# Reordering the input-projection tile stream so that the v and g blocks run ahead of the gate batches, with the matching ScalarE and VectorE program order

A Trainium2 kernel in raw Bass, reviewed for correctness before it was run.

## The reference

~~~python
import jax
import jax.numpy as jnp
from jax import lax
import numpy as np
D_MODEL = 1024
BATCH = 1
SEQ = 128
DEPTH = 1
DEC_BATCH = 1
DEC_SEQ = 256
PAST_LEN = 128
GRID_W = 64
D_CONV = D_MODEL
D_RNN = D_MODEL
N_RNN_HEADS = 8
RNN_HEAD_DIM = D_RNN // N_RNN_HEADS
CONV_MIX_W = 3
CONV_MIX_LEFT = 1
RNN_CONV_W = 4
RNN_CONV_LEFT = 2
RG_C = 8.0
N_GROUPS = 4
EXPERTS_PER_GROUP = 8
N_EXPERTS = N_GROUPS * EXPERTS_PER_GROUP
TOP_K = 2
D_EXPERT = 512
EPS = 1e-6
D_IN = 3 * D_CONV + 2 * D_RNN + 2 * D_MODEL
IN_SPLITS = (D_CONV, 2 * D_CONV, 3 * D_CONV, 3 * D_CONV + D_RNN, 3 * D_CONV + 2 * D_RNN,
             3 * D_CONV + 2 * D_RNN + D_MODEL)
F32 = jnp.float32
kernel_name = 'hybrid_conv_rglru_hmoe_diffusion_step'
def rmsnorm(x, g):
    xf = x.astype(F32)
    y = xf * lax.rsqrt(jnp.mean(xf * xf, axis=-1, keepdims=True) + EPS)
    return (y * g.astype(F32)).astype(x.dtype)
def dwconv(x, w, left):
    k_w = w.shape[0]
    n_pos = x.shape[1]
    xp = jnp.pad(x, ((0, 0), (left, k_w - 1 - left), (0, 0)))
    y = xp[:, 0:n_pos] * w[0]
    for k in range(1, k_w):
        y = y + xp[:, k:k + n_pos] * w[k]
    return y
def conv_over_tokens(x, w, left, on_grid):
    if on_grid:
        b, n, ch = x.shape
        rows = n // GRID_W
        return dwconv(x.reshape(b * rows, GRID_W, ch), w, left).reshape(b, n, ch)
    return dwconv(x, w, left)
def linear_scan(a, u, h0, reverse):
    first = -1 if reverse else 0
    u = u.at[:, first].add(a[:, first] * h0)
    def combine(l, r):
        a_l, u_l = l
        a_r, u_r = r
        return a_l * a_r, a_r * u_l + u_r
    _, h = lax.associative_scan(combine, (a, u), axis=1, reverse=reverse)
    return h
def rg_lru(xc, h0, w_a, b_a, w_x, b_x, lam, reverse):
    bsz, n, _ = xc.shape
    xh = xc.reshape(bsz, n, N_RNN_HEADS, RNN_HEAD_DIM)
    r = jax.nn.sigmoid(jnp.einsum('bnhi,hij->bnhj', xh, w_a).reshape(bsz, n, D_RNN) + b_a).astype(F32)
    i = jax.nn.sigmoid(jnp.einsum('bnhi,hij->bnhj', xh, w_x).reshape(bsz, n, D_RNN) + b_x).astype(F32)
    log_a = -RG_C * r * jax.nn.softplus(-lam.astype(F32))
    a = jnp.exp(log_a)
    u = jnp.sqrt(-jnp.expm1(2.0 * log_a)) * (i * xc.astype(F32))
    h = linear_scan(a, u, h0.astype(F32), reverse)
    h_last = h[:, 0] if reverse else h[:, -1]
    return h, h_last
def token_mixer(h, h0, on_grid, p):
    u = h @ p['w_in']
    b_c, c_c, v_c, x_r, g_r, m_a, m_b = jnp.split(u, IN_SPLITS, axis=-1)
    y_a = (b_c * conv_over_tokens(c_c * v_c, p['conv_w'], CONV_MIX_LEFT, on_grid)) @ p['w_conv_out']
    x_c = conv_over_tokens(x_r, p['rnn_conv_w'], RNN_CONV_LEFT, False) + p['rnn_conv_b']
    h_f, last_f = rg_lru(x_c, h0[:, 0], p['w_gate_a'][0], p['b_gate_a'][0], p['w_gate_x'][0],
                         p['b_gate_x'][0], p['lam'][0], False)
    h_b, last_b = rg_lru(x_c, h0[:, 1], p['w_gate_a'][1], p['b_gate_a'][1], p['w_gate_x'][1],
                         p['b_gate_x'][1], p['lam'][1], True)
    y_b = ((h_f + h_b).astype(h.dtype) * jax.nn.gelu(g_r)) @ p['w_rnn_out']
    merged = jax.nn.sigmoid(m_a) * y_a + jax.nn.sigmoid(m_b) * y_b
    return merged @ p['w_o'], jnp.stack([last_f, last_b], axis=1)
def hier_moe(h, p):
    bsz, n, d = h.shape
    t = h.reshape(bsz * n, d)
    lg = (t @ p['w_router_group'] + p['b_router_group']).astype(F32)
    pg = jax.nn.softmax(lg, axis=-1)
    grp = jnp.argmax(lg, axis=-1)
    p_grp = jnp.take_along_axis(pg, grp[:, None], axis=-1)
    le = (t @ p['w_router_expert'] + p['b_router_expert']).astype(F32)
    le = le.reshape(-1, N_GROUPS, EXPERTS_PER_GROUP)
    le_g = jnp.take_along_axis(le, grp[:, None, None], axis=1)[:, 0]
    pe = jax.nn.softmax(le_g, axis=-1)
    top_p, top_i = lax.top_k(pe, TOP_K)
    wts = p_grp * top_p / jnp.sum(top_p, axis=-1, keepdims=True)
    ids = grp[:, None] * EXPERTS_PER_GROUP + top_i
    gates = jnp.sum(jax.nn.one_hot(ids, N_EXPERTS, dtype=F32) * wts[..., None], axis=1).astype(t.dtype)
    y = jnp.zeros_like(t)
    for e in range(N_EXPERTS):
        z = jax.nn.silu(t @ p['w1'][e]) * (t @ p['w3'][e])
        y = y + gates[:, e:e + 1] * (z @ p['w2'][e])
    return y.reshape(bsz, n, d)
def layer(x, cond, h0, on_grid, p):
    mod = (jax.nn.silu(cond) @ p['w_ada'] + p['b_ada'])[:, None, :]
    sh1, sc1, g1, sh2, sc2, g2 = jnp.split(mod, 6, axis=-1)
    h = rmsnorm(x, p['g_norm1']) * (1 + sc1) + sh1
    mix, h_last = token_mixer(h, h0, on_grid, p)
    x = x + g1 * mix
    h = rmsnorm(x, p['g_norm2']) * (1 + sc2) + sh2
    x = x + g2 * hier_moe(h, p)
    return x, h_last
def setup_inputs(seed: int = 0) -> dict:
    key = jax.random.key(seed)
    ks = jax.random.split(key, 32)
    nrm = jax.random.normal
    s_d = D_MODEL ** -0.5
    a0 = jax.random.uniform(ks[14], (DEPTH, 2, D_RNN), F32, minval=0.9, maxval=0.999)
    s = a0 ** (1.0 / RG_C)
    lam = jnp.log(s) - jnp.log1p(-s)
    return {
        'x_prompt': nrm(ks[0], (BATCH, SEQ, D_MODEL), F32),
        'x_sample': nrm(ks[1], (DEC_BATCH, DEC_SEQ, D_MODEL), F32),
        'state_rnn': 0.5 * nrm(ks[2], (DEC_BATCH, DEPTH, 2, D_RNN), F32),
        'c': nrm(ks[3], (DEC_BATCH, D_MODEL), F32),
        'c_ctx': nrm(ks[4], (D_MODEL,), F32),
        'w_ada': s_d * nrm(ks[5], (DEPTH, D_MODEL, 6 * D_MODEL), F32),
        'b_ada': 0.02 * nrm(ks[6], (DEPTH, 6 * D_MODEL), F32),
        'g_norm1': 1.0 + 0.02 * nrm(ks[7], (DEPTH, D_MODEL), F32),
        'g_norm2': 1.0 + 0.02 * nrm(ks[8], (DEPTH, D_MODEL), F32),
        'w_in': s_d * nrm(ks[9], (DEPTH, D_MODEL, D_IN), F32),
        'conv_w': (CONV_MIX_W ** -0.5) * nrm(ks[10], (DEPTH, CONV_MIX_W, D_CONV), F32),
        'w_conv_out': (D_CONV ** -0.5) * nrm(ks[11], (DEPTH, D_CONV, D_MODEL), F32),
        'rnn_conv_w': (RNN_CONV_W ** -0.5) * nrm(ks[12], (DEPTH, RNN_CONV_W, D_RNN), F32),
        'rnn_conv_b': 0.02 * nrm(ks[13], (DEPTH, D_RNN), F32),
        'w_gate_a': (RNN_HEAD_DIM ** -0.5) * nrm(ks[15], (DEPTH, 2, N_RNN_HEADS, RNN_HEAD_DIM, RNN_HEAD_DIM), F32),
        'b_gate_a': 0.02 * nrm(ks[16], (DEPTH, 2, D_RNN), F32),
        'w_gate_x': (RNN_HEAD_DIM ** -0.5) * nrm(ks[17], (DEPTH, 2, N_RNN_HEADS, RNN_HEAD_DIM, RNN_HEAD_DIM), F32),
        'b_gate_x': 0.02 * nrm(ks[18], (DEPTH, 2, D_RNN), F32),
        'lam': lam,
        'w_rnn_out': (D_RNN ** -0.5) * nrm(ks[19], (DEPTH, D_RNN, D_MODEL), F32),
        'w_o': s_d * nrm(ks[20], (DEPTH, D_MODEL, D_MODEL), F32),
        'w_router_group': s_d * nrm(ks[21], (DEPTH, D_MODEL, N_GROUPS), F32),
        'b_router_group': 0.01 * nrm(ks[22], (DEPTH, N_GROUPS), F32),
        'w_router_expert': s_d * nrm(ks[23], (DEPTH, D_MODEL, N_EXPERTS), F32),
        'b_router_expert': 0.01 * nrm(ks[24], (DEPTH, N_EXPERTS), F32),
        'w1': s_d * nrm(ks[25], (DEPTH, N_EXPERTS, D_MODEL, D_EXPERT), F32),
        'w3': s_d * nrm(ks[26], (DEPTH, N_EXPERTS, D_MODEL, D_EXPERT), F32),
        'w2': (D_EXPERT ** -0.5) * nrm(ks[27], (DEPTH, N_EXPERTS, D_EXPERT, D_MODEL), F32),
        'g_final': 1.0 + 0.02 * nrm(ks[28], (D_MODEL,), F32),
    }
def reference(x_prompt, x_sample, state_rnn, c, c_ctx, w_ada, b_ada, g_norm1, g_norm2, w_in,
              conv_w, w_conv_out, rnn_conv_w, rnn_conv_b, w_gate_a, b_gate_a, w_gate_x, b_gate_x,
              lam, w_rnn_out, w_o, w_router_group, b_router_group, w_router_expert,
              b_router_expert, w1, w3, w2, g_final):
    layers = [dict(w_ada=w_ada[l], b_ada=b_ada[l], g_norm1=g_norm1[l], g_norm2=g_norm2[l],
                   w_in=w_in[l], conv_w=conv_w[l], w_conv_out=w_conv_out[l],
                   rnn_conv_w=rnn_conv_w[l], rnn_conv_b=rnn_conv_b[l], w_gate_a=w_gate_a[l],
                   b_gate_a=b_gate_a[l], w_gate_x=w_gate_x[l], b_gate_x=b_gate_x[l], lam=lam[l],
                   w_rnn_out=w_rnn_out[l], w_o=w_o[l], w_router_group=w_router_group[l],
                   b_router_group=b_router_group[l], w_router_expert=w_router_expert[l],
                   b_router_expert=b_router_expert[l], w1=w1[l], w3=w3[l], w2=w2[l])
              for l in range(DEPTH)]
    cond_ctx = c_ctx[None, :]
    h0_ctx = jnp.zeros((x_prompt.shape[0], 2, D_RNN), F32)
    xp = x_prompt
    finals = []
    for l in range(DEPTH):
        xp, h_last = layer(xp, cond_ctx, h0_ctx, False, layers[l])
        finals.append(h_last)
    state_rnn_new = jnp.stack(finals, axis=1).astype(x_prompt.dtype)
    y_prompt = rmsnorm(xp, g_final)
    xs = x_sample
    for l in range(DEPTH):
        xs, _ = layer(xs, c, state_rnn[:, l], True, layers[l])
    y_sample = rmsnorm(xs, g_final)
    return (y_prompt, y_sample, state_rnn_new)
_drawn_inputs = setup_inputs
def setup_inputs(seed=0):
    import zlib
    import numpy as np
    out = dict(_drawn_inputs(seed))
    spreads = {}
    factors = {'b_gate_a': 21.615,
     'b_gate_x': 6.456,
     'b_router_group': 4.497,
     'b_router_expert': 6.658,
     'g_norm2': 3.017}
    for name, (base, spread) in spreads.items():
        noise = np.random.default_rng([zlib.crc32(name.encode()), seed]).standard_normal(out[name].shape)
        drawn = base * np.exp(spread * noise) if base else spread * noise
        out[name] = jnp.asarray(drawn.astype(out[name].dtype))
    for name, factor in factors.items():
        out[name] = (out[name] * factor).astype(out[name].dtype)
    return out
~~~

## The kernel before

This version passed the check below.

Parts that the change does not touch are left out, as marked.

~~~python
from contextlib import ExitStack
import concourse.bass as bass
from concourse import mybir
F32 = mybir.dt.float32
F32R = mybir.dt.float32r
U32 = mybir.dt.uint32
I32 = mybir.dt.int32
ALU = mybir.AluOpType
ACT = mybir.ActivationFunctionType
AX_X = mybir.AxisListType.X
P = 128
EPS = 1e-6
RG_C = 8.0
GRID_W = 64
def layer_program(nc, x_prompt, x_sample, state_rnn, c, c_ctx, w_ada, b_ada, g_norm1, g_norm2, w_in,
                  conv_w, w_conv_out, rnn_conv_w, rnn_conv_b, w_gate_a, b_gate_a, w_gate_x, b_gate_x,
                  lam, w_rnn_out, w_o, w_router_group, b_router_group, w_router_expert,
                  b_router_expert, w1, w3, w2, g_final, y_prompt, y_sample, state_new):
    D = w_o.shape[1]
    NP_TOK = x_prompt.shape[1]
    NS_TOK = x_sample.shape[1]
    T = NP_TOK + NS_TOK
    TT = T // P
    KD = D // P
    NG = w_router_group.shape[2]
    NE = w_router_expert.shape[2]
    EG = NE // NG
    FE = w1.shape[3]
    JF = FE // P
    assert NP_TOK == P and D == 1024 and FE == 512 and NS_TOK % GRID_W == 0
    CW = 512
    CT = CW // P
    SLOTS = 4
    MSLOTS = 8
    LAP = 8
    SUBS = 3
    QUART = KD * CW // 4
    BANKS = 8
    GAP = 3
    S0 = NP_TOK + GAP
    TG = S0 + NS_TOK
    ROWS = NS_TOK // GRID_W
    CG = 1 + NP_TOK + 1 + ROWS * (GRID_W + 1)
    CAP = 64
    OB = 4
    OC = (T - CAP) // OB
    OT = OB * OC
    assert CAP + OT == T
    UNUSED = 2048
    assert UNUSED >= 4 * T
    BADA, CCTX, CSMP, GN1, GN2, STF, STB = 0, 48, 56, 64, 72, 80, 88
    CVW, RCW, RCB, BGA, BGX, LAM, NPAR = 96, 120, 152, 160, 176, 192, 208
    NPA = 96
    h2_dram = nc.dram_tensor("h2_rows", [T, D], F32).ap()
    oy_dram = nc.dram_tensor("overflow_rows", [NE * OT, D], F32).ap()
    mod_dram = nc.dram_tensor("modulation_rows", [2 * 4 * KD, P], F32).ap()
    ada_v = w_ada[0].rearrange("(k p) n -> p k n", p=P)
    win_v = w_in[0].rearrange("(k p) n -> p k n", p=P)
    wco_v = w_conv_out[0].rearrange("(k p) n -> p k n", p=P)
    wro_v = w_rnn_out[0].rearrange("(k p) n -> p k n", p=P)
    wo_v = w_o[0].rearrange("(k p) n -> p k n", p=P)
    w1_v = w1[0].rearrange("e (p k) n -> e p (k n)", p=P)
    w3_v = w3[0].rearrange("e (p k) n -> e p (k n)", p=P)
    w2_v = w2[0].rearrange("e (j p) n -> e p j n", p=P)
    w2c_v = w2[0].rearrange("e (p j) n -> e p (j n)", p=P)
    U_COL = {"b": 0, "c": D, "v": 2 * D, "xr": 3 * D, "g": 4 * D, "ma": 5 * D, "mb": 6 * D}
    stream, chunks = [], []
    def add_chunk(kind, half):
        chunks.append((kind, half))
        for m in range(CT):
            stream.append((kind, CT * half + m))
    def add_gates(b):
        for h in (2 * b, 2 * b + 1):
            for d in range(2):
                for x in range(2):
                    stream.append(("gate", h, d, x))
    WO_ON = [("wo", 0, 0), ("wo", 0, 1), ("x1T", 0, 0), ("x1T", 0, 1), ("wo", 1, 0), ("route", 0), ("wo", 1, 1),
             ("rank", 0), ("x1T", 1, 0), ("x1T", 1, 1), ("wo", 2, 0), ("route", 1), ("x1T", 2, 0), ("wo", 2, 1),
             ("rank", 1), ("x1T", 2, 1), ("route", 2), ("rank", 2), ("count",), ("x0",), ("list",)]
    assert TT == 3
    W_IN = [("xr", 0), 0, ("xr", 1), ("c", 0), 1, ("v", 0), ("b", 0), 2, ("g", 0), ("c", 1), 3, ("v", 1),
            ("b", 1), ("g", 1), ("ma", 0), ("ma", 1), ("mb", 0), ("mb", 1)]
    START = [("par", 0), ("par", 1), ("adaR", 0), ("xT", 0), ("xT", 1), ("xT", 2), ("xT", 3), ("adaR", 1),
             ("adaC", 0), ("xT", 4), ("xT", 5), ("xT", 6), ("xT", 7), ("adaR", 2), ("adaC", 1),
             ("adaC", 2), ("adaR", 3), ("adaC", 3)]
    stream += START
    chunks += [("ada", j) for j in range(4)]
    ADA_AFTER = {("v", 0): 4, ("b", 0): 5, ("g", 0): 6, ("c", 1): 7, ("v", 1): 8, ("b", 1): 9, ("g", 1): 10,
                 ("ma", 0): 11}
    for item in W_IN:
        if isinstance(item, int):
            add_gates(item)
        else:
            add_chunk(*item)
            if item in ADA_AFTER:
                j = ADA_AFTER[item]
                if j > 4:
                    stream.append(("adaC", j - 1))
                chunks.append(("ada", j))
                stream.append(("adaR", j))
    stream += [("adaC", 11)]
    add_chunk("yb", 0)
    stream += [("modT",), ("rc",)]
    add_chunk("yb", 1)
    add_chunk("ya", 0)
    add_chunk("ya", 1)
    stream += [("state",)]
    NSPLIT = len(chunks)
    chunks += [("wo", 0), ("wo", 1)]
    stream += WO_ON
    N_OF = {s: n for n, s in enumerate(stream)}
    C_OF = {s: n for n, s in enumerate(chunks)}
    SPLIT = [n for n in range(NSPLIT) if chunks[n][0] != "ada"]
    NQ = 4 * len(SPLIT)
    N1 = len(chunks)
    PAIRS = NE // 2
    assert len(N_OF) == len(stream) and N1 % SLOTS == 0 and NQ % SUBS == 0
    with ExitStack() as ctx:
        def sb(name, shape, dt=F32):
            return ctx.enter_context(nc.sbuf_tensor(name, shape, dt))
        def sem(name):
            return ctx.enter_context(nc.semaphore(name))
        CHUNK = 4 * KD * CW
        HALF = P // 2
        assert CAP == HALF
        TROWS = 80
        XW, ZW = KD * HALF, JF * HALF
        MHL = 4 * (XW + ZW)
        sizes = {"ring": SLOTS * CHUNK, "gw": CHUNK, "cp": 4 * 2 * 4 * CG, "ra": max(CHUNK + MHL, 8 * KD * T),
                 "xcy": 4 * KD * TG, "hg": 4 * KD * T, "xrp": 4 * 2 * (TG + 3), "lru": 4 * 4 * 4 * TG,
                 "sub": SUBS * 2 * 4 * QUART}
        sizes = {name: -(-size // 32) * 32 for name, size in sizes.items()}
        arena = sb("arena", [P, sum(sizes.values()) // 4])
        base, at = {}, nc.sbuf_base - sum(sizes.values())
        for name, size in sizes.items():
            base[name] = at
            at += size
        def over(name, region, shape, dt=F32, offset=0):
            return nc.alloc_sbuf_tensor_at(name, shape, dt, offset=base[region] + offset)
        ring = over("ring", "ring", [P, SLOTS, KD * CW])
        gate_w = over("gate_w", "gw", [P, KD * CW])
        cp = over("cp", "cp", [P, 2 * 4 * CG])
        h_hl = over("h_hl", "ra", [P, 2, KD, T], F32R)
        mod_sb = over("mod_sb", "gw", [P, 3, 2, D])
        x_T = over("x_T", "ra", [P, KD, HALF])
        zT_buf = over("zT_buf", "ra", [P, ZW], offset=4 * XW)
        slot5 = over("slot5", "ra", [P, KD * CW], offset=MHL)
        hs_hl = over("hs_hl", "gw", [P, 2, KD, T], F32R)
        assert 4 * 2 * KD * T <= sizes["ra"] and 8 * KD * T <= sizes["gw"] + sizes["cp"]
        xcy = over("xcy", "xcy", [P, KD * TG])
        hg = over("hg", "hg", [P, KD * T])
        lru = over("lru", "lru", [P, 4 * 4 * TG])
        xrp = over("xrp", "xrp", [P, 2, TG + 3])
        subs = over("subs", "sub", [P, SUBS, 2, QUART], F32R)
        slot6 = over("slot6", "lru", [P, KD * CW], offset=4 * KD * T)
        slot7 = over("slot7", "lru", [P, KD * CW], offset=4 * KD * T + CHUNK)
        row_junk = over("row_junk", "lru", [P, D], offset=4 * KD * T + 2 * CHUNK)
        assert 4 * KD * T + 2 * CHUNK + 4 * D <= sizes["lru"] + sizes["sub"]
        oh = sb("oh", [P, 2 * TT * 2 * NE + TT * NE + TT * 2 * 2 * CAP])
        pT = sb("pT", [P, NPAR])
        ident = sb("ident", [P, P])
        ones = sb("ones", [P, P])
        before = sb("before", [P, P])
        iota = sb("iota", [P, T])
        tok = sb("tok", [P, 2, TT])
        cvec = sb("cvec", [P, KD, 32])
        assert TT * CAP <= 32 * KD
        selc = sb("selc", [P, 2])
        mod = sb("mod", [P, 2 * KD, 2])
        mod2 = sb("mod2", [P, 2, 4, KD])
        A1 = sb("A1", [P, KD, 2])
# ... lines 172 to 193 left out
        bank = [ctx.enter_context(nc.psum_tensor(f"bank{i}", [P, 512], F32)) for i in range(BANKS)]
# ... lines 195 to 218 left out
        SA = lru[:, 0:KD * T].rearrange("p (k t) -> p k t", k=KD)
        SB = lru[:, KD * T:2 * KD * T].rearrange("p (k t) -> p k t", k=KD)
# ... lines 221 to 228 left out
        ABUF = 4
# ... lines 230 to 242 left out
        LAST_SPREAD = (3, 5, 0, 1, 7, 2)
# ... lines 244 to 419 left out
        SPREAD = (3, 5, 7)
        FIRST_T = (4, 5)
# ... lines 422 to 424 left out
        IN_RING = (0, 1, 5, 6)
        ZT_BANK = (6, 0)
# ... lines 427 to 653 left out
        def _(eng):
# ... lines 655 to 750 left out
            spare = N_OF[("adaR", 2)] % BANKS
            assert spare == N_OF[("xr", SUBS)] % BANKS
            for name, number in START:
                if (name, number) == ("adaC", 3):
# ... lines 755 to 758 left out
            constants(spare, 4)
            for n, item in enumerate(W_IN):
                if isinstance(item, int):
                    if item == 0:
# ... lines 763 to 1038 left out
        def _(eng):
# ... lines 1040 to 1049 left out
            def feed(last_q):
                while fed[0] <= min(last_q, NQ - 1):
# ... lines 1052 to 1057 left out
                    fed[0] += 1
            def ada_copy(j):
                ps, free = tile(("adaR", j))
                if j < 4:
# ... lines 1062 to 1067 left out
                eng.activation(dst, ps[:, :], ACT.Copy).then_inc(free, 1)
            def feed_behind(kind, k):
                feed(quarter_of(kind, k) + SUBS)
            def rows_of(dst, src, sem_):
# ... lines 1072 to 1094 left out
            for name, number in START[2:]:
                if name == "xT":
                    ps, free = tile(("xT", number))
                    eng.activation(xTr[:, number, :], ps[:, 0:T], ACT.Copy).then_inc(free, 1)
                elif name == "adaR":
                    ada_copy(number)
            for k in range(KD):
                eng.wait_ge(h_whole, k + 1)
                eng.activation(h_hl[:, 0, k, :], xTr[:, k, :], ACT.Copy).then_inc(act_hi, 1)
                if 1 <= k <= SUBS:
                    feed(k - 1)
            eng.wait_ge(pads_zero, 2)
            def copy_xr(h):
                ps, free = tile(("xr", h))
                if h >= 2:
                    eng.wait_ge(xc_ready, h - 1)
                eng.activation(xrp[:, h % 2, 2:2 + NP_TOK], ps[:, 0:NP_TOK], ACT.Copy)
                eng.activation(xrp[:, h % 2, 2 + S0:2 + TG], ps[:, NP_TOK:T], ACT.Copy)\
                    .then_inc(free, 1)
                feed_behind("xr", h)
            def gate_sigmoids(b):
                if b >= 1:
                    eng.wait_ge(batch_done, b)
                for h in (2 * b, 2 * b + 1):
                    for d in range(2):
                        for x, (dst, bias) in enumerate(((r_b, BGA), (i_b, BGX))):
                            ps, free = tile(("gate", h, d, x))
                            col = bias + d * KD + h
                            eng.activation(dst[:, d, h % 2, :], ps[:, 0:TG], ACT.Sigmoid,
                                           bias=pT[:, col:col + 1]).then_inc(free, 1)
            def gate_exps(b):
                for h in (2 * b, 2 * b + 1):
                    for d in range(2):
                        for x in range(2):
                            n = N_OF[("gate", h, d, x)]
                            eng.wait_ge(bank_free[n % BANKS], n // BANKS + 1)
                if b == 0:
                    eng.wait_ge(rate_ready, 1)
                for h in (2 * b, 2 * b + 1):
                    for d in range(2):
                        col = d * KD + h
                        eng.activation(a_b[:, d, h % 2, :], r_b[:, d, h % 2, :], ACT.Exp,
                                       scale=rate[:, 0, col:col + 1]).then_inc(exp_done, 1)
                for h in (2 * b, 2 * b + 1):
                    for d in range(2):
                        col = d * KD + h
                        eng.activation(r_b[:, d, h % 2, :], r_b[:, d, h % 2, :], ACT.Tanh,
                                       scale=rate[:, 1, col:col + 1]).then_inc(exp_done, 1)
            def gate_roots(b):
                eng.wait_ge(q_ready, b + 1)
                eng.activation(r_f, r_f, ACT.Sqrt).then_inc(root_done, 1)
            def copy_c(half):
                for m in range(CT):
                    ps, free = tile(("c", CT * half + m))
                    if half:
                        eng.wait_ge(conv_done, m + 1)
                    eng.activation(cpad[:, m, 1:1 + NP_TOK], ps[:, 0:NP_TOK], ACT.Copy)
                    eng.activation(cpad[:, m, 2 + NP_TOK:].rearrange("p (r q) -> p r q", r=ROWS)[:, :, 0:GRID_W],
                                   ps[:, NP_TOK:T].rearrange("p (r q) -> p r q", r=ROWS), ACT.Copy)\
                        .then_inc(free, 1)
                    feed_behind("c", CT * half + m)
                if half:
                    ada_copy(7)
            def gelus(half):
                for m in range(CT):
                    k = CT * half + m
                    ps, free = tile(("g", k))
                    if k >= 2:
                        eng.wait_ge(hg_ready, k - 1)
                    else:
                        eng.wait_ge(xc_ready, KD)
                    eng.activation(gtmp[:, k % 2, :], ps[:, 0:T], ACT.Gelu_apprx_tanh).then_inc(free, 1)
                    feed_behind("g", k)
                ada_copy(6 if half == 0 else 10)
            def follow(kind, half):
                for m in range(CT):
                    feed_behind(kind, CT * half + m)
            copy_xr(0)
            copy_xr(1)
            then(eng.activation(sp[:, 0, :], pT[:, LAM:NPAR], ACT.Abs))
            eng.activation(sp[:, 1, :], sp[:, 0, :], ACT.Exp, scale=-1.0).then_inc(lam_exp, 1)
            copy_xr(2)
            copy_xr(3)
            gate_sigmoids(0)
            gate_exps(0)
            copy_xr(4)
            copy_xr(5)
            gate_roots(0)
            copy_xr(6)
            copy_xr(7)
            copy_c(0)
            gate_sigmoids(1)
            gate_exps(1)
            feed_behind("v", 0)
            gate_roots(1)
            follow("v", 0)
            ada_copy(4)
            follow("b", 0)
            ada_copy(5)
            gate_sigmoids(2)
            gate_exps(2)
            feed_behind("g", 0)
            gate_roots(2)
            gelus(0)
            copy_c(1)
            gate_sigmoids(3)
            gate_exps(3)
            feed_behind("v", 4)
            gate_roots(3)
            follow("v", 1)
            ada_copy(8)
            follow("b", 1)
            ada_copy(9)
            gelus(1)
            eng.wait_ge(batch_done, 4)
            for kind, dst in (("ma", SA), ("mb", SB)):
                for k in range(KD):
                    ps, free = tile((kind, k))
                    eng.activation(dst[:, k, :], ps[:, 0:T], ACT.Sigmoid).then_inc(free, 1)
                    feed_behind(kind, k)
                    if kind == "ma" and k == CT - 1:
                        ada_copy(11)
                    if kind == "mb":
                        eng.wait_ge(hg_ready, KD)
                        eng.activation(hs_hl[:, 0, k, :], hs[:, k, :], ACT.Copy).then_inc(act_hi, 1)
            eng.wait_ge(hs_split, KD)
            rows_of(x_rows[:, 0, :], x_prompt[0], x_again)
            rows_of(x_rows[:, 1:TT, :], x_sample[0].rearrange("(t p) d -> p t d", p=P), x_again)
            for k in range(KD):
                feed_behind("yb", k)
                if k == CT - 1:
                    ps, free = tile(("modT",))
                    eng.activation(mod_rows, ps[0:2 * 4 * KD, 0:P], ACT.Copy).then_inc(free, 1)
                    wait_read(eng, ("modT",))
                    eng.dma_start(mod_dram[:, :], mod_rows).then_inc(mod_out, 16)
                if k == 2:
                    for kk in range(KD):
                        wait_read(eng, ("b", kk))
                        eng.activation(h_hl[:, 0, kk, :], ya_in[:, kk, :], ACT.Copy).then_inc(act_hi, 1)
            follow("ya", 0)
            follow("ya", 1)
            wait_tile(eng, ("yb", KD - 1))
            ps, free = tile(("state",))
            eng.activation(st_sb, ps[0:16, 0:P], ACT.Copy).then_inc(free, 1)
            wait_read(eng, ("state",))
            eng.dma_start(state_new[0, 0].rearrange("d (k p) -> (d k) p", p=P), st_sb)\
                .then_inc(state_out, 16)
            def x1_copy(t, half):
                ps, free = tile(("x1T", t, half))
                if half == 0 and t >= 1:
                    wait_tile(eng, ("route", t - 1))
                eng.activation(x1T[:, 4 * half:4 * half + 4, :].rearrange("p k t -> p (k t)"),
                               ps[:, :], ACT.Copy).then_inc(free, 1)
            def square(t):
                eng.wait_ge(x1_ready, 2 * t + 2)
                eng.activation(row_junk[:, :], x_rows[:, t, :], ACT.Square, accum_out=stat[:, 1, 0, t:t + 1])\
                    .then_inc(ssq_ready, 1)
            def root(t):
                eng.wait_ge(mean_ready, t + 2)
                eng.activation(stat[:, 1, 2, t:t + 1], stat[:, 1, 1, t:t + 1], ACT.Sqrt)\
                    .then_inc(rms_ready, 1)
            def store(t):
                eng.wait_ge(h2_ready, t + 1)
                eng.dma_start(h2_dram[t * P:(t + 1) * P, :], h2[:, t % 2, :]).then_inc(h2_out[t], 16)
            def top_exps(t):
                eng.wait_ge(tops_ready, t + 1)
                eng.activation(rt[:, t, 0:NG], lg[:, t, 0:NG], ACT.Exp, bias=rt[:, t, 32:33],
                               accum_out=rt[:, t, 33:34])
                eng.activation(rt[:, t, 34:35], rt[:, t, 35:36], ACT.Exp).then_inc(texp_ready, 1)
            square(0)
            root(0)
            x1_copy(0, 0)
            x1_copy(0, 1)
            square(1)
            root(1)
            store(0)
            x1_copy(1, 0)
            x1_copy(1, 1)
            store(1)
            x1_copy(2, 0)
            square(2)
            x1_copy(2, 1)
            root(2)
            store(2)
            ps, _ = tile(("x0",))
            eng.wait_ge(h2_out[1], 16)
            eng.activation(xg[0:CAP, 1, 0:CW], ps[0:HALF, :], ACT.Copy).then_inc(x0_copied, 1)
            eng.wait_ge(xg_used, 1)
            eng.activation(x_T[:, 0:4, :], bank[FIRST_T[0]][:, :].rearrange("p (m t) -> p m t", m=4)[:, :, 0:HALF], ACT.Copy)\
                .then_inc(xT_a, 1)
            for t in range(TT):
                top_exps(t)
            def rows_copy(e):
                eng.wait_ge(xg_used, e + 1)
                eng.activation(x_T[:, 0:4, :], bank[0][:, :].rearrange("p (m t) -> p m t", m=4)[:, :, 0:HALF], ACT.Copy)\
                    .then_inc(xT_a, 1)
            def zT_copy(e):
                for h in range(2):
                    blocks = slice(h * JF // 2, (h + 1) * JF // 2)
                    eng.wait_ge(zT_done, e * 2 + h + 1)
                    eng.activation(zT_buf[:, :].rearrange("p (j t) -> p j t", j=JF)[:, blocks, :],
# ... lines 1296 to 1358 left out
        def _(eng):
# ... lines 1360 to 1434 left out
            def conv_rnn(h):
                wait_read(eng, ("xr", h))
                src = xrp[:, h % 2, :]
                then(eng.tensor_scalar(xc[:, h, :], src[:, 0:TG], pT[:, RCW + h:RCW + h + 1],
# ... lines 1439 to 1447 left out
            def decay_rates():
# ... lines 1449 to 1459 left out
                then(eng.tensor_scalar(sp[:, 5, :], pT[:, LAM:NPAR], -1.0, 0.0, ALU.mult, ALU.max))
                then(eng.scalar_tensor_tensor(out=sp[:, 5, :], in0=sp[:, 4, :], scalar=2.0,
                                              in1=sp[:, 5, :], op0=ALU.mult, op1=ALU.add))
                eng.tensor_scalar(rate[:, 0, :], sp[:, 5, :], -RG_C, None, ALU.mult)
                eng.tensor_scalar(rate[:, 1, :], sp[:, 5, :], RG_C, None, ALU.mult).then_inc(rate_ready, 1)
            def gate_inputs(b):
                for h in (2 * b, 2 * b + 1):
                    for d in range(2):
                        n = N_OF[("gate", h, d, 1)]
                        eng.wait_ge(bank_free[n % BANKS], n // BANKS + 1)
                eng.wait_ge(xc_ready, 2 * b + 2)
                for d in range(2):
                    eng.tensor_tensor(i_b[:, d, :, :], i_b[:, d, :, :], xc[:, 2 * b:2 * b + 2, :], ALU.mult)
                eng.wait_ge(exp_done, 8 * (b + 1))
                then(eng.tensor_tensor(q_f, a_f, a_f, ALU.mult))
                eng.scalar_tensor_tensor(out=r_f, in0=q_f, scalar=1.0, in1=r_f, op0=ALU.add,
                                         op1=ALU.mult).then_inc(q_ready, 1)
            def scans(b):
                eng.wait_ge(root_done, b + 1)
                then(eng.tensor_tensor(i_f, i_f, r_f, ALU.mult))
                eng.memset(a_b[:, :, :, NP_TOK:S0], 0.0)
                then(eng.memset(i_b[:, :, :, NP_TOK:S0], 0.0))
                then(eng.tensor_copy(i_b[:, 0, :, S0 - 1], pT[:, STF + 2 * b:STF + 2 * b + 2]))
                for hh in range(2):
                    h = 2 * b + hh
                    eng.tensor_tensor_scan(r_b[:, 0, hh, :], a_b[:, 0, hh, :], i_b[:, 0, hh, :], 0.0,
                                           ALU.mult, ALU.add)
                    last = eng.tensor_tensor_scan(r_b[:, 1, hh, ::-1], a_b[:, 1, hh, ::-1],
                                                  i_b[:, 1, hh, ::-1], pT[:, STB + h:STB + h + 1],
                                                  ALU.mult, ALU.add)
                then(last)
                for a, z0, n in ((0, 0, NP_TOK), (NP_TOK, S0, NS_TOK)):
                    eng.tensor_tensor(hs[:, 2 * b:2 * b + 2, a:a + n], r_b[:, 0, :, z0:z0 + n],
                                      r_b[:, 1, :, z0:z0 + n], ALU.add)
                eng.tensor_copy(stc[:, 2 * b:2 * b + 2], r_b[:, 0, :, NP_TOK - 1])
                eng.tensor_copy(stc[:, KD + 2 * b:KD + 2 * b + 2], r_b[:, 1, :, 0]).then_inc(batch_done, 1)
            def conv_grid(half):
                for m in range(CT):
                    k = CT * half + m
                    n = N_OF[("c", k)]
                    eng.wait_ge(bank_free[n % BANKS], n // BANKS + 1)
                    ps, free = tile(("v", k))
                    src = cpad[:, m, :]
                    grid = src[:, 2 + NP_TOK:].rearrange("p (r q) -> p r q", r=ROWS)[:, :, 0:GRID_W]
                    eng.tensor_tensor(src[:, 1:1 + NP_TOK], ps[:, 0:NP_TOK], src[:, 1:1 + NP_TOK], ALU.mult)
                    eng.tensor_tensor(grid, ps[:, NP_TOK:T].rearrange("p (r q) -> p r q", r=ROWS), grid,
                                      ALU.mult).then_inc(free, 1)
                    eng.wait_ge(free, N_OF[("v", k)] // BANKS + 1)
                    if half:
                        wait_read(eng, ("b", m))
                    dst = ycv[:, m, 0:CG - 2]
                    then(eng.tensor_scalar(dst, src[:, 0:CG - 2], pT[:, CVW + k:CVW + k + 1], None, ALU.mult))
                    for tap in range(1, 3):
                        col = CVW + tap * KD + k
                        ins = eng.scalar_tensor_tensor(out=dst, in0=src[:, tap:tap + CG - 2],
                                                       scalar=pT[:, col:col + 1], in1=dst,
                                                       op0=ALU.mult, op1=ALU.add)
                        if tap < 2:
                            then(ins)
                    ins.then_inc(conv_done, 1)
            def times_b(half):
                for m in range(CT):
                    k = CT * half + m
                    eng.wait_ge(conv_done, k + 1)
                    ps, free = tile(("b", k))
                    y = ycv[:, m, :]
                    eng.tensor_tensor(ya_in[:, k, 0:NP_TOK], ps[:, 0:NP_TOK], y[:, 0:NP_TOK], ALU.mult)
                    eng.tensor_tensor(
                        ya_in[:, k, NP_TOK:T].rearrange("p (r q) -> p r q", r=ROWS),
                        ps[:, NP_TOK:T].rearrange("p (r q) -> p r q", r=ROWS),
                        y[:, 1 + NP_TOK:1 + NP_TOK + ROWS * (GRID_W + 1)]
                        .rearrange("p (r q) -> p r q", r=ROWS)[:, :, 0:GRID_W], ALU.mult)\
                        .then_inc(free, 1)
            def times_gelu(half):
                for m in range(CT):
                    k = CT * half + m
                    n = N_OF[("g", k)]
                    eng.wait_ge(bank_free[n % BANKS], n // BANKS + 1)
                    eng.wait_ge(batch_done, k // 2 + 1)
                    eng.tensor_tensor(hs[:, k, :], hs[:, k, :], gtmp[:, k % 2, :], ALU.mult)\
                        .then_inc(hg_ready, 1)
            conv_rnn(0)
            conv_rnn(1)
            decay_rates()
            conv_rnn(2)
            conv_rnn(3)
            gate_inputs(0)
            for h in range(4, KD):
                conv_rnn(h)
            scans(0)
            gate_inputs(1)
            conv_grid(0)
            scans(1)
            times_b(0)
            ada_columns(4)
            gate_inputs(2)
            times_gelu(0)
            ada_columns(5)
            scans(2)
            ada_columns(6)
            gate_inputs(3)
            conv_grid(1)
            scans(3)
            ada_columns(7)
            times_b(1)
            ada_columns(8)
            ada_columns(9)
            norm2_gain()
            times_gelu(1)
            ada_columns(10)
            for k in range(KD):
                eng.wait_ge(hg_ready, k + 1)
                split_lo(hs_hl, hs, k, KD + k + 1, hs_split)
            ada_columns(11)
            eng.wait_ge(router_in, 32)
            eng.wait_ge(gain_ready, 2)
            for cnd in range(2):
                eng.tensor_tensor(wr_gain[:, cnd, :, :], wr[:, :, :],
                                  mod2[:, cnd, 2, :].unsqueeze(2).to_broadcast([P, KD, NG + NE]), ALU.mult)\
                    .then_inc(wr_ready, 1)
            def router_constants():
                ps, free = tile(("rc",))
                eng.wait_ge(bias_in, 32)
                for cnd in range(2):
                    last = eng.tensor_tensor(rc[:, cnd, :], ps[:, 64 * cnd:64 * cnd + NG + NE], br[:, :], ALU.add)
                last.then_inc(free, 1)
            for k in range(KD):
                if k == CT:
                    router_constants()
                ps, free = tile(("yb", k))
                wait_read(eng, ("mb", k))
                eng.tensor_tensor(SB[:, k, :], ps[:, 0:T], SB[:, k, :], ALU.mult).then_inc(free, 1)
                if k == 2:
                    for kk in range(KD):
                        split_lo(h_hl, ya_in, kk, 2 * KD + kk + 1, ya_split)
            for k in range(KD):
                ps, free = tile(("ya", k))
                wait_read(eng, ("ma", k))
                eng.tensor_tensor(SA[:, k, :], ps[:, 0:T], SA[:, k, :], ALU.mult).then_inc(free, 1)
                wait_read(eng, ("ya", k))
                wait_read(eng, ("yb", k))
                eng.tensor_tensor(SA[:, k, :], SA[:, k, :], SB[:, k, :], ALU.add).then_inc(merged_ready, 1)
            def residual(t, half):
                cnd = 0 if t == 0 else 1
                cols = slice(half * CW, (half + 1) * CW)
                ps, free = tile(("wo", t, half))
                if half or t:
                    eng.wait_ge(x1_ready, 2 * t + half)
                eng.tensor_tensor(wo_tmp, ps[:, :], G1[:, cnd, cols], ALU.mult).then_inc(free, 1)
                eng.wait_ge(free, N_OF[("wo", t, half)] // BANKS + 1)
                eng.tensor_tensor(x_rows[:, t, cols], x_rows[:, t, cols], wo_tmp, ALU.add).then_inc(x1_ready, 1)
            def mean(t):
                eng.wait_ge(ssq_ready, TT + t + 1)
                mean_square(1, slice(t, t + 1))
            def over_root(t):
                eng.wait_ge(rms_ready, t + 2)
                then(eng.reciprocal(stat[:, 1, 0, t:t + 1], stat[:, 1, 2, t:t + 1]))
            def norm2(t):
                cnd = 0 if t == 0 else 1
                eng.wait_ge(x1_gain, 2 * t + 2)
                if t >= 2:
                    eng.wait_ge(h2_out[t - 2], 16)
                    eng.wait_ge(x0_used, t - 1)
                eng.scalar_tensor_tensor(out=h2[:, t % 2, :], in0=x1_gained,
                                         scalar=stat[:, 1, 0, t:t + 1], in1=B2[:, cnd, :],
                                         op0=ALU.mult, op1=ALU.add).then_inc(h2_ready, 1)
            def choose(t):
                r, u = rt[:, t, :], rti[:, t, :]
                cnd = 0 if t == 0 else 1
                ps, free = tile(("route", t))
                wait_read(eng, ("rc",))
                eng.scalar_tensor_tensor(out=lg[:, t, 0:NG], in0=ps[:, 0:NG], scalar=stat[:, 1, 0, t:t + 1],
                                         in1=rc[:, cnd, 0:NG], op0=ALU.mult, op1=ALU.add)
                eng.scalar_tensor_tensor(out=le[:, t, :], in0=ps[:, NG:NG + NE], scalar=stat[:, 1, 0, t:t + 1],
                                         in1=rc[:, cnd, NG:], op0=ALU.mult, op1=ALU.add).then_inc(free, 1)
                wait_read(eng, ("route", t))
                then(eng.max(r[:, 8:16], lg[:, t, :]))
                then(eng.max_index(u[:, 0:8], r[:, 8:16], lg[:, t, :]))
                then(eng.tensor_copy(r[:, 36:37], u[:, 0:1]))
                then(eng.tensor_scalar(r[:, 40:40 + NG], iota[:, 0:NG], r[:, 36:37], -3.0e38, ALU.not_equal, ALU.mult))
                then(eng.tensor_tensor(le[:, t, :].rearrange("p (g e) -> p g e", g=NG),
                                       le[:, t, :].rearrange("p (g e) -> p g e", g=NG),
                                       r[:, 40:40 + NG].unsqueeze(2).to_broadcast([P, NG, EG]), ALU.add))
                then(eng.max(r[:, 24:32], le[:, t, :]))
                then(eng.max_index(u[:, 8:16], r[:, 24:32], le[:, t, :]))
                then(eng.tensor_copy(r[:, 46:48], u[:, 8:10]))
                for k in range(2):
                    last = eng.tensor_scalar(pick[:, t, k, :], iota[:, 0:NE], r[:, 46 + k:47 + k], None,
                                             ALU.is_equal)
                then(last)
                eng.tensor_tensor(both[:, t, :], pick[:, t, 0, :], pick[:, t, 1, :], ALU.add)\
                    .then_inc(both_ready, 1)
# ... lines 1652 to 1887 left out
_INS = ['x_prompt', 'x_sample', 'state_rnn', 'c', 'c_ctx', 'w_ada', 'b_ada', 'g_norm1', 'g_norm2', 'w_in',
# ... lines 1889 to 1891 left out
def kernel(**inputs):
# ... lines 1893 to 1898 left out
    for name in _INS:
        a = _np.ascontiguousarray(inputs[name])
        arrays[f"in_{name}"] = a
        args.append(nc.dram_tensor(f"in_{name}", a.shape, _mybir.dt.from_np(a.dtype), kind="ExternalInput").ap())
    d = inputs["c"].shape[1]
    outs = [inputs["x_prompt"].shape, inputs["x_sample"].shape, (inputs["x_prompt"].shape[0], 1, 2, d)]
    for i, shape in enumerate(outs):
        args.append(nc.dram_tensor(f"out_{i}", shape, _mybir.dt.float32, kind="ExternalOutput").ap())
# ... lines 1907 to 1910 left out
~~~

## The change

The change places the `("v", 0)`, `("g", 0)` and `("v", 1)` projection blocks before gate batches 1, 2 and 3, so that TensorE has dense projection work while the RG-LRU recurrence of the previous batch finishes. The ScalarE and VectorE programs are reordered to match: the weight feeding behind v and the gelus now come before the gate sigmoids they used to follow, and the grid convolution before the gate inputs it used to follow. The order of the weight chunks, the buffers and the arithmetic are unchanged.

~~~diff
--- before.py
+++ after.py
@@ -77,9 +77,9 @@
     WO_ON = [("wo", 0, 0), ("wo", 0, 1), ("x1T", 0, 0), ("x1T", 0, 1), ("wo", 1, 0), ("route", 0), ("wo", 1, 1),
              ("rank", 0), ("x1T", 1, 0), ("x1T", 1, 1), ("wo", 2, 0), ("route", 1), ("x1T", 2, 0), ("wo", 2, 1),
              ("rank", 1), ("x1T", 2, 1), ("route", 2), ("rank", 2), ("count",), ("x0",), ("list",)]
     assert TT == 3
-    W_IN = [("xr", 0), 0, ("xr", 1), ("c", 0), 1, ("v", 0), ("b", 0), 2, ("g", 0), ("c", 1), 3, ("v", 1),
+    W_IN = [("xr", 0), 0, ("xr", 1), ("c", 0), ("v", 0), 1, ("b", 0), ("g", 0), 2, ("c", 1), ("v", 1), 3,
             ("b", 1), ("g", 1), ("ma", 0), ("ma", 1), ("mb", 0), ("mb", 1)]
     START = [("par", 0), ("par", 1), ("adaR", 0), ("xT", 0), ("xT", 1), ("xT", 2), ("xT", 3), ("adaR", 1),
              ("adaC", 0), ("xT", 4), ("xT", 5), ("xT", 6), ("xT", 7), ("adaR", 2), ("adaC", 1),
              ("adaC", 2), ("adaR", 3), ("adaC", 3)]
@@ -1182,28 +1182,28 @@
             gate_roots(0)
             copy_xr(6)
             copy_xr(7)
             copy_c(0)
+            follow("v", 0)
+            ada_copy(4)
             gate_sigmoids(1)
             gate_exps(1)
-            feed_behind("v", 0)
+            feed_behind("b", 0)
             gate_roots(1)
-            follow("v", 0)
-            ada_copy(4)
             follow("b", 0)
             ada_copy(5)
+            gelus(0)
             gate_sigmoids(2)
             gate_exps(2)
-            feed_behind("g", 0)
+            feed_behind("c", CT)
             gate_roots(2)
-            gelus(0)
             copy_c(1)
+            follow("v", 1)
+            ada_copy(8)
             gate_sigmoids(3)
             gate_exps(3)
-            feed_behind("v", 4)
+            feed_behind("b", CT)
             gate_roots(3)
-            follow("v", 1)
-            ada_copy(8)
             follow("b", 1)
             ada_copy(9)
             gelus(1)
             eng.wait_ge(batch_done, 4)
@@ -1546,20 +1546,20 @@
             gate_inputs(0)
             for h in range(4, KD):
                 conv_rnn(h)
             scans(0)
+            conv_grid(0)
             gate_inputs(1)
-            conv_grid(0)
             scans(1)
             times_b(0)
             ada_columns(4)
-            gate_inputs(2)
             times_gelu(0)
             ada_columns(5)
+            gate_inputs(2)
             scans(2)
             ada_columns(6)
+            conv_grid(1)
             gate_inputs(3)
-            conv_grid(1)
             scans(3)
             ada_columns(7)
             times_b(1)
             ada_columns(8)
~~~

## The check

The check is the build for the chip, then a run in the instruction-level simulator with its race detector on. The run must end, and the outputs must be finite and agree with the reference within bounds. The ways it can end:

A. it passes
B. a data race: two accesses to the same memory (SBUF, PSUM or DRAM) that nothing orders, a PSUM bank conflict among them
C. a semaphore race: a wait that different increments can meet, or an increment or clear that is not ordered with a wait and can change what the wait sees
D. deadlock or hang: instructions wait on each other for ever, whether the build finds the cycle, the simulator stops, or the run times out
E. NaN or inf turns up in an output or on the way
F. wrong values: finite, but they differ from the reference by more than the check allows
G. a read of memory that was never written or still holds another tile's data, or an access out of bounds
H. the build refuses the kernel: no space, an operand or instruction that the hardware rules do not allow, or a check of the builder such as low-precision accumulation
I. the chip stops the program with an error

## The review, before the run

**Tile numbers.** `START` has 18 entries, so `("xr", 0)` is tile 18. The new stream continues as follows:
- gates0 22-29, xr4-7 30-33, c0-3 34-37, v0-3 38-41, adaR4 42
- gates1 43-50, b0-3 51-54, adaC4 55, adaR5 56, g0-3 57-60, adaC5 61, adaR6 62
- gates2 63-70, c4-7 71-74, adaC6 75, adaR7 76, v4-7 77-80, adaC7 81, adaR8 82
- gates3 83-90, b4-7 91-94

From tile 91 on the numbers equal the old ones. Tile n uses bank n % 8, so TensorE cannot start it until tile n-8 is freed.

**Weight feed.** Removing integers from `W_IN` leaves the same chunk order, so chunk and quarter numbers do not move. ScalarE feeds through quarter 14 after c3. `follow("v", 0)` reaches 18, `feed_behind("b", 0)` 19, `follow("b", 0)` 22 and `gelus(0)` 26. Each feed is ahead of the tile that TensorE next needs. Safe.

**gates1 (banks of 35-42).** c1-3 and adaR4 are freed by ScalarE before `gate_sigmoids(1)`. v0-3 are freed by `conv_grid(0)`, which was moved ahead of `gate_inputs(1)`. Safe.

**g0-3 and gates2.** g0-3 reuse banks of 49-52; b0 and b1 are freed by `times_b(0)`. `gelus(0)` waits on `hg_ready` from `times_gelu(0)`, which, besides the gelu of the same `k`, needs only `batch_done` 2. Safe.

**gates3 (banks of 75-82): the least trusted place.**
- adaC6 (75) is released by `ada_columns(6)`, and v4-7 (77-80) by `conv_grid(1)`. Both precede `gate_inputs(3)`, so tiles 83-88 can run.
- adaR7 (76) and adaR8 (82) are copied by ScalarE before `gate_sigmoids(3)`.
- adaC7 is tile 81, in bank 1. Its reader is `ada_columns(7)`, which VectorE still issues after `gate_inputs(3)` and `scans(3)`.
- Gate tile 89 (h=7, d=1, x=0) is also bank 1. TensorE must see 11 frees there; tiles 1, 9, ..., 73 give 10, and the eleventh is that of tile 81.
- `gate_inputs(3)` runs `eng.wait_ge(bank_free[n % BANKS], n // BANKS + 1)` for x=1 tiles 84, 86, 88 and 90. The last needs `bank_free[2] >= 12`, which comes only when ScalarE has read tile 90. TensorE issues tile 90 after 89.

TensorE therefore waits for `ada_columns(7)`, VectorE waits in `gate_inputs(3)` for tile 90, and ScalarE waits in `gate_sigmoids(3)` for tile 89. Each engine runs its own in-order stream and meets the others only through semaphores, as the Trainium skill's "Trainium Architecture — The Big Picture" says. Nothing breaks the ring.

In the old stream gates3 were 77-84 and reused 69-76. The last adaC there was adaC6, so `ada_columns(7)` could stay late. The body of `ada_columns` is not shown; the forecast assumes that it frees its own adaC tile, and all its old positions agree with that.

**Buffer reuse.**
- If `ya_in` lies over `xc` in `xcy`, `times_b(0)` overwrites heads 0-3 only after `gate_inputs(1)`, and `times_b(1)` comes after `gate_inputs(3)`.
- `cpad` is rewritten behind `conv_done`, `ycv` behind `wait_read(eng, ("b", m))`, and `gtmp` behind `xc_ready` or `hg_ready`.
- `r_b`, `i_b` and `a_b` are guarded by `batch_done`. `hs` in `times_gelu(0)` is ordered by `batch_done` 1 and 2.

No new race was found.

**Numerics, shapes, dtypes, initialisation.** Apart from the PSUM banks of the renumbered tiles, no instruction changed its operands, so these stand as in the passing version.

Chances: A 4%, B 2%, C 1%, D 90%, E 0.5%, F 1%, G 0.5%, H 0.5%, I 0.5%.

Forecast: D

## The result

The version deadlocked.

~~~text
DeadlockException: Deadlock detected!
simulate(): machine quiescent with 27 timeline(s) still parked — deadlock:
  core 0 I-128: parked on SemWait { wait: SyncWait { sync_type: semaphore, id: 109, ant_name: Some("lo_by_gpsimd"), wait_mode: sem_ge_imm, wait_value: Some(33), wait_reg: None }, receive_overhead_ns: 0 }
  core 0 I-1936: parked on DeviceAcquire { device: Engine { engine: PE, component: WAIT_STAGE }, role: OTHER, parts: DeviceParts { mask: 65535, mode: 0 } }
  core 0 I-1936: parked on SemWait { wait: SyncWait { sync_type: semaphore, id: 114, ant_name: Some("bank_free1"), wait_mode: sem_ge_imm, wait_value: Some(11), wait_reg: None }, receive_overhead_ns: 29 }
  core 0 I-1938: parked on DeviceAcquire { device: Engine { engine: PE, component: WAIT_STAGE }, role: OTHER, parts: DeviceParts { mask: 65535, mode: 0 } }
  core 0 I-1940: parked on DeviceAcquire { device: Engine { engine: PE, component: WAIT_STAGE }, role: OTHER, parts: DeviceParts { mask: 65535, mode: 0 } }
  core 0 I-477: parked on SemWait { wait: SyncWait { sync_type: semaphore, id: 108, ant_name: Some("hi_ready"), wait_mode: sem_ge_imm, wait_value: Some(36), wait_reg: None }, receive_overhead_ns: 35 }
  core 0 I-479: parked on DeviceAcquire { device: Engine { engine: Pool, component: WAIT_STAGE }, role: OTHER, parts: DeviceParts { mask: 65535, mode: 0 } }
  core 0 I-481: parked on DeviceAcquire { device: Engine { engine: Pool, component: WAIT_STAGE }, role: OTHER, parts: DeviceParts { mask: 65535, mode: 0 } }
  core 0 I-483: parked on DeviceAcquire { device: Engine { engine: Pool, component: WAIT_STAGE }, role: OTHER, parts: DeviceParts { mask: 65535, mode: 0 } }
  core 0 I-485: parked on DeviceAcquire { device: Engine { engine: Pool, component: WAIT_STAGE }, role: OTHER, parts: DeviceParts { mask: 65535, mode: 0 } }
  core 0 I-487: parked on DeviceAcquire { device: Engine { engine: Pool, component: WAIT_STAGE }, role: OTHER, parts: DeviceParts { mask: 65535, mode: 0 } }
  core 0 I-489: parked on DeviceAcquire { device: Engine { engine: Pool, component: WAIT_STAGE }, role: OTHER, parts: DeviceParts { mask: 65535, mode: 0 } }
  core 0 I-491: parked on DeviceAcquire { device: Engine { engine: Pool, component: WAIT_STAGE }, role: OTHER, parts: DeviceParts { mask: 65535, mode: 0 } }
  core 0 I-493: parked on DeviceAcquire { device: Engine { engine: Pool, component: WAIT_STAGE }, role: OTHER, parts: DeviceParts { mask: 65535, mode: 0 } }
  core 0 I-501: parked on DeviceAcquire { device: Engine { engine: Pool, component:
~~~

## The repair

A later version passed the same check. Against the failing version:

~~~diff
--- before.py
+++ after.py
@@ -1552,21 +1552,21 @@
             scans(1)
             times_b(0)
             ada_columns(4)
             times_gelu(0)
             ada_columns(5)
             gate_inputs(2)
             scans(2)
             ada_columns(6)
             conv_grid(1)
+            ada_columns(7)
             gate_inputs(3)
             scans(3)
-            ada_columns(7)
             times_b(1)
             ada_columns(8)
             ada_columns(9)
             norm2_gain()
             times_gelu(1)
             ada_columns(10)
             for k in range(KD):
                 eng.wait_ge(hg_ready, k + 1)
                 split_lo(hs_hl, hs, k, KD + k + 1, hs_split)
~~~

## Why

**Where the tiles sit.** Counted from `START` and the new `W_IN`, `("c", 1)` is 71-74, adaC6 is 75, adaR7 is 76, v4-7 are 77-80, adaC7 is 81 and adaR8 is 82. Gate batch 3 is 83-90. Tile n uses bank n % 8, so gate tile 89 (h=7, d=1, x=0) shares bank 1 with tile 81. The earlier tiles of bank 1 are 1, 9, 17, 25, 33, 41, 49, 57, 65, 73 and 81. Tile 89 therefore needs eleven frees, and the eleventh is that of adaC7.

**Code order on each engine.**
- TensorE issues tile 81, then 89, then 90.
- VectorE runs `gate_inputs(3)`, `scans(3)`, `ada_columns(7)`, in that order.
- ScalarE takes the tiles of `gate_sigmoids(3)` in stream order, so 89 comes before 90.

**Who waits for whom.**
1. TensorE at tile 89 waits for the free of tile 81, which `ada_columns(7)` gives.
2. VectorE has not reached that call. In `gate_inputs(3)` its line `eng.wait_ge(bank_free[n % BANKS], n // BANKS + 1)` for tile 90 asks for `bank_free[2] >= 12`.
3. That increment comes from ScalarE after it reads tile 90. ScalarE is still waiting for tile 89 to be written.

The tool line `ant_name: Some("bank_free1")` with `wait_value: Some(11)`, parked with TensorE's wait stage, is step 1 exactly.

The `hi_ready` wait for 36 fits as a consequence. If one quarter belongs to each projection tile, ScalarE's last feed before `gate_sigmoids(3)` is `follow("v", 1)`. It reaches quarter 31 + 3 = 34, which makes 35 quarters. The 36th would come from `feed_behind("b", CT)`, after the sigmoids.

**The lines at fault.** The `W_IN` edit puts `("v", 1)` in front of batch 3, and `add_chunk` is followed there by `stream.append(("adaC", j - 1))`, so adaC7 also moves in front of batch 3. The VectorE edit moved `conv_grid(1)` ahead of `gate_inputs(3)` but left `ada_columns(7)` behind `scans(3)`. Before the change gates3 were 77-84 and reused 69-76. The adaC tiles there were adaC5 (69) and adaC6 (75), both read before `gate_inputs(3)`, and adaC7 was tile 89, after the gates.

**The repair.** It moves only `ada_columns(7)`, to just before `gate_inputs(3)`. Tile 81 needs the bank of tile 73, a `c` tile that ScalarE frees in `copy_c(1)`, so VectorE can read adaC7 without waiting for any gate tile of batch 3. Its free lets 89 and then 90 run. This removes the ring rather than silencing the check: the later version passed. `copy_c(1)` and the moved feeds, `gelus(0)` and `conv_grid` calls are the same in the failing and the passing version, so none of them had to change.

**Not settled.** The bodies of `ada_columns` and of TensorE's bank wait are not shown. The printed message breaks off before any line that can be tied to VectorE or ScalarE, so their parking places are derived from the code. The waiter on `lo_by_gpsimd` at 33 is not identified. It cannot be the root, since moving one VectorE call was enough.

## On a chip

It would hang on a chip too: the three engines wait on semaphores that none of them can raise. The Trainium skill's "Debugging Trainium Hangs" names an unsatisfiable set of semaphore waits as a cause of kernel hangs, and "TensorE: Matmul & The Clock Gate" says that matmuls start in program order, so tile 90 cannot pass 89. No chip run is shown.

## The review in hindsight

The review named the fault and chose D. The deciding step was to renumber the whole stream and to ask, for gate batches 1 and 3, who frees the eight earlier tiles whose banks each batch reuses; for batch 3 it named the reader of all eight. That gave "adaC7 is tile 81, in bank 1" and "TensorE must see 11 frees there", and the tool printed the same semaphore and value.

It then closed the ring through all three engines instead of stopping at one late reader. It also compared with the old stream, which explains why the late `ada_columns(7)` had been harmless. One premise it could not see, that `ada_columns` frees its own tile, was stated as an assumption, and the repair bears it out. TensorE's bank wait is not shown either; the review stated it as a fact, and the printed `bank_free1` line bears it out.

## What to carry to other kernels

When tiles in a rotating set of PSUM banks are reordered, renumber the stream and list for each moved group the tiles whose banks it reuses. For each of those, check that the call that frees it comes, in its engine's order, before any wait on the group's own results. Look also at tiles that travel with a block implicitly, as the adaC and adaR tiles do behind a projection chunk here: their readers need the same check and may have to move with them.
